# A change to a kernel

A Trainium2 kernel in Tile. Each change is traced through the code before it is run; then its result is given, and at the end why.

## The inputs

From the reference program:

~~~python
D_MODEL = 1024
BATCH = 1
SEQ = 1024
DEPTH = 1
PLE_DIM = 256
HEAD_DIM = 64
FOX_HEADS = 8
SB_HEADS = 8
FOX_WIDTH = FOX_HEADS * HEAD_DIM
SB_WIDTH = SB_HEADS * HEAD_DIM
D_FF = 2816
Q_BLOCK = 128
EPS = 1e-6
FORGET_BIAS_INIT = 2.0
IN_SIZES = (FOX_WIDTH, FOX_WIDTH, FOX_WIDTH, FOX_HEADS, SB_WIDTH, SB_WIDTH, SB_WIDTH, D_MODEL, D_MODEL)
IN_WIDTH = 3 * FOX_WIDTH + FOX_HEADS + 3 * SB_WIDTH + 2 * D_MODEL
kernel_name = "hybrid_fox_stickbreak_macaron_ple"
_drawn_inputs = setup_inputs
def setup_inputs(seed: int = 0) -> dict:
    key = jax.random.key(seed)
    ks = jax.random.split(key, 24)
    def w(k, shape, fan_in):
        return jax.random.normal(k, shape, jnp.float32) * (fan_in ** -0.5)
    def gain(k, shape):
        return 1.0 + 0.05 * jax.random.normal(k, shape, jnp.float32)
    L = DEPTH
    return {
        "x": jax.random.normal(ks[0], (BATCH, SEQ, D_MODEL), jnp.float32),
        "p": jax.random.normal(ks[1], (DEPTH, BATCH, SEQ, PLE_DIM), jnp.float32),
        "ffn1_norm": gain(ks[2], (L, D_MODEL)),
        "ffn1_w_gate": w(ks[3], (L, D_MODEL, D_FF), D_MODEL),
        "ffn1_w_up": w(ks[4], (L, D_MODEL, D_FF), D_MODEL),
        "ffn1_w_down": w(ks[5], (L, D_FF, D_MODEL), D_FF),
        "mix_norm": gain(ks[6], (L, D_MODEL)),
        "w_in": w(ks[7], (L, D_MODEL, IN_WIDTH), D_MODEL),
        "forget_bias": FORGET_BIAS_INIT + 0.1 * jax.random.normal(ks[8], (L, FOX_HEADS), jnp.float32),
        "q_norm": gain(ks[9], (L, HEAD_DIM)),
        "k_norm": gain(ks[10], (L, HEAD_DIM)),
        "w_branch_fox": w(ks[11], (L, FOX_WIDTH, D_MODEL), FOX_WIDTH),
        "w_branch_sb": w(ks[12], (L, SB_WIDTH, D_MODEL), SB_WIDTH),
        "w_out": w(ks[13], (L, D_MODEL, D_MODEL), D_MODEL),
        "ffn2_norm": gain(ks[14], (L, D_MODEL)),
        "ffn2_w_gate": w(ks[15], (L, D_MODEL, D_FF), D_MODEL),
        "ffn2_w_up": w(ks[16], (L, D_MODEL, D_FF), D_MODEL),
        "ffn2_w_down": w(ks[17], (L, D_FF, D_MODEL), D_FF),
        "ple_norm": gain(ks[18], (L, D_MODEL)),
        "w_ple_gate": w(ks[19], (L, D_MODEL, D_MODEL), D_MODEL),
        "w_ple_proj": w(ks[20], (L, PLE_DIM, D_MODEL), PLE_DIM),
    }
def setup_inputs(seed=0):
    import zlib
    import numpy as np
    out = dict(_drawn_inputs(seed))
    spreads = {}
    factors = {'ffn1_norm': 2.688,
     'forget_bias': 33.536,
     'q_norm': 7.221,
     'k_norm': 7.121,
     'ffn2_norm': 3.37,
     'ple_norm': 56.208}
    for name, (base, spread) in spreads.items():
        noise = np.random.default_rng([zlib.crc32(name.encode()), seed]).standard_normal(out[name].shape)
        drawn = base * np.exp(spread * noise) if base else spread * noise
        out[name] = __import__('jax').numpy.asarray(drawn.astype(out[name].dtype))
    for name, factor in factors.items():
        out[name] = (out[name] * factor).astype(out[name].dtype)
    return out
~~~

## The kernel

This version passes the check below. Parts that the changes do not touch are left out, as marked.

~~~python
from contextlib import ExitStack
from itertools import chain as seq, islice
import types
import concourse.bass as bass
import concourse.tile as tile
from concourse import mybir
from concourse._compat import with_exitstack
from concourse.masks import make_identity
F32 = mybir.dt.float32
F32R = mybir.dt.float32r
BF16 = mybir.dt.bfloat16
AF = mybir.ActivationFunctionType
# ... lines 13 to 15 left out
P = 128
S = 1024
D = 1024
FF = 2816
KD = D // P
NT = S // P
NF = FF // 256
HD = 64
NH = 8
EPS = 1e-6
# ... lines 26 to 37 left out
):
    nc = tc.nc
    cp = ctx.enter_context(tc.tile_pool(name="const", bufs=1))
    st = ctx.enter_context(tc.tile_pool(name="stats", bufs=4))
    sb = ctx.enter_context(tc.tile_pool(name="sb", bufs=2))
    pp = ctx.enter_context(tc.tile_pool(name="pp", bufs=2, space=bass.MemoryType.PSUM))
    dp = ctx.enter_context(tc.tile_pool(name="dram", bufs=1, space=bass.MemoryType.DRAM))
# ... lines 45 to 48 left out
    def slot(tag, shape, dt=F32):
        pad = -shape[-1] % 16
        t = sb.tile([*shape[:-1], shape[-1] + pad], dt, tag=tag, bufs=BUFS[tag], name=nm(tag))
        return t[:, :, :shape[-1]] if pad else t
    def stat(shape, tag, bufs=4):
        return st.tile(shape, F32, tag=tag, bufs=bufs, name=nm(tag))
    ring = [0, 0, 0]
    def bank(tag):
        return pp.tile([P, 512], F32, tag=tag, bufs=PSUM[tag], name=nm("ps"))
# ... lines 58 to 63 left out
    last = {}
    manual = [False]
    def pe(ins):
        order("pe", ins)
# ... lines 68 to 71 left out
        last[key] = ins
    def f(ap):
        return ap.bitcast(F32)
    def run(steps):
        for _ in steps:
            pass
    def weave(steps, side):
        done = 0
        for _ in steps:
# ... lines 81 to 84 left out
    def split(hi, lo, src, eng_hi, eng_lo, ordered=False):
# ... lines 86 to 92 left out
    def wraw_load(pieces, nk, n, tag="RAW"):
        raw = slot(tag, [P, nk, n])
        c = 0
        for src in pieces:
# ... lines 97 to 100 left out
    def wsplit(raw, nk, n, tags=("WH", "WL"), eng_lo=nc.gpsimd):
# ... lines 102 to 107 left out
    def wlow(raw, hi, nk, n, tag, eng_lo=nc.gpsimd):
# ... lines 109 to 130 left out
    ones1 = cp.tile([P, 1], F32, name="ones1")
    nc.vector.memset(ones1[:], 1.0)
    gains = cp.tile([P, 4, KD], F32, name="gains")
    for i, gain in enumerate((ffn1_norm, mix_norm, ffn2_norm, ple_norm)):
        nc.scalar.dma_start(gains[:, i, :], gain[0])
    xd = dp.tile([KD, P, S], F32, name="x_mid")
    pd = dp.tile([KD, P, S], F32, name="p_proj")
    yd = dp.tile([8, 2, P, S], F32, name="y_pairs")
# ... lines 139 to 192 stand in the diff
    def load_res(X, src, half, b):
        nc.sync.dma_start(X[half][:, 4 * b:4 * b + 4, :], src[4 * b:4 * b + 4, :, half * 512:half * 512 + 512].rearrange("k p n -> p k n"))
# ... lines 195 to 227 stand in the diff
            norm_sq(N[0], t)
# ... lines 229 to 276 stand in the diff
        eng.tensor_add(s12[:, 0, :], g1[:, 1, :], g2[:, 1, :])
        eng.tensor_sub(s12[:, 1, :], s12[:, 0, :], g1[:, 0, :])
        eng.tensor_sub(s34[:, 0, :], g1[:, 0, :], g1[:, 1, :])
        eng.tensor_sub(s34[:, 1, :], g2[:, 0, :], s12[:, 1, :])
# ... lines 281 to 283 left out
    def make_down(wdown, hid, chunks, scale, sum_tags):
        D_ = {}
        OP = {}
        A_ = {}
# ... lines 288 to 312 left out
        def load_hid(c, i, held=None):
            raw = A_[c, i] = []
# ... lines 315 to 330 left out
        def prep(c, i):
            wt = D_[c, *((0, 0), (1, 0), ("t2",), ("t1",), (1, 1), (0, 1), (1, 0))[i]]
            for which, src in ((1, wt), (0, A_.pop((c, i), ()))):
                k = 0
                for s in src:
                    k = operand(c, i, which, k, s)
            if c + 1 < len(chunks):
                if i == 3:
                    wd_block(c + 1, 0, 0, ("WH", "WH"))
                    wd_block(c + 1, 1, 0, (("RAW", "RAW"), ("WL", "WL"))[(c + 1) % 2])
                elif i == 5:
                    wd_block(c + 1, 0, 1, ("T", "T"))
                    wd_block(c + 1, 1, 1, ("T", "T"))
            if c and i < 2 or i in (3, 4):
                wd_sums(c, (1, 2, None, 3, 4)[i])
        def product(c, i, X):
            g = 0 if i in (0, 2, 5, 6) else 1
            fresh = i in (0, 1, 3)
            if fresh:
                groups[g] = [bank(t) for t in (("sc", "sc", "sc", "av"), ("pt", "pf", "pt", "pf"))[g]]
            act, wt = OP.pop((c, i))
            nk = chunks[c][1] - chunks[c][0]
            half, d = PR[i][2]
            def matmuls(t):
                n = 0
                for a, b in ((0, 0), (0, 1), (1, 0)):
                    for k in range(nk):
                        pe(nc.tensor.matmul(groups[g][t][:], wt[:, b, k, t * P:(t + 1) * P], act[:, a, k, :], start=(fresh and n == 0), stop=(i in (6, 1, 4) and n == 3 * nk - 1), skip_group_check=True))
                        n += 1
            def evict(t):
                xs = X[half][:, d * 4 + t, :]
                if scale == 1.0:
                    nc.vector.tensor_add(xs, groups[g][t][:], xs)
                else:
                    nc.vector.scalar_tensor_tensor(xs, groups[g][t][:], scale, xs, ALU.mult, ALU.add)
# ... lines 366 to 372 stand in the diff
        return seqn + [(n, 1), (n - 1, 4), (n, 2), (n, 6), (n, 5), (n, 7), (n - 1, 3), (n, 3), (n, 4)]
    def make_up(N, src, nm_, tags, first_fn, first_done=None, over=None):
        B = {}
        W, hls, E = {}, {}, {}
        turns = {"hl": 0}
        def load(n):
            W[n] = {"r": [slot(t, [P, 4, 256]) for t in tags["raw"].get(n, (("WH", "WH"), ("KH", "KL"))[n % 2])]}
            for kh in range(2):
                nc.sync.dma_start(W[n]["r"][kh][:], src(n)[:, 4 * kh:4 * kh + 4, :])
        def part(n, m):
            r = W[n]["r"]
            one, two = slice(0, P), slice(P, 256)
            if m in (6, 7):
                return W[n]["s"][:, 7 - m]
# ... lines 387 to 407 stand in the diff
            W[n]["s"] = slot(tags["sum"].get(n, "RAW"), [P, 2, 4, P])
            a11, a21, a22, s3, s2 = part(n, 1), part(n, 5), part(n, 4), part(n, 7), part(n, 6)
            eng.tensor_sub(s3, a11, a21)
            eng.tensor_add(a21, a21, a22)
            eng.tensor_sub(s2, a21, a11)
        def last_sum(n, eng=nc.gpsimd):
            eng.tensor_sub(part(n, 2), part(n, 2), part(n, 6))
        def prep(n, m, eng=nc.vector):
            if m == (2 if n == 3 else 1) and n > 2:
# ... lines 417 to 423 stand in the diff
                last_sum(n)
            if m == 3:
                if n + 2 < nm_:
                    load(n + 2)
# ... lines 428 to 510 stand in the diff
                for q in range(4):
                    combo_s(q, 7)
            elif s == 2:
                last_sum(1, nc.vector)
                last_sum(2, nc.vector)
            if 1 < s < 6:
# ... lines 517 to 523 stand in the diff
        LA = 4
        nm_ = 2 * NF
        seqn = up_order(nm_)
        U = make_up(N, lambda n: wsrc[n % 2][:, :, n // 2 * 256:n // 2 * 256 + 256], nm_, tags, AF.Silu)
        E = U.E
        def evict(n, m, ps):
# ... lines 530 to 532 left out
            e1, e2 = E[n]
# ... lines 534 to 567 left out
        with tc.manual_schedule():
            U.evict = evict
            entry(U)
            for s, (n, m) in enumerate(seqn):
# ... lines 572 to 577 left out
                if s + LA < len(seqn):
                    if seqn[s + LA] == (nm_ - 2, 3):
                        down.wd_block(0, 0, 0, ("WH", "WH"))
                        down.load_hid(0, 0)
                if (n, m) == (nm_ - 1, 7):
                    down.wd_block(0, 1, 0, ("RAW", "RAW"))
                    down.load_hid(0, 1)
                    down.prep(0, 0)
                elif (n, m) == (nm_ - 1, 3):
                    down.wd_block(0, 0, 1, ("T", "T"))
                    down.wd_block(0, 1, 1, ("T", "T"))
            down.load_hid(0, 2)
            X = [slot("X", [P, KD, 512]) for _ in range(2)]
            def load_resid(half):
                for b in range(2):
                    load_res(X, resid, half, b)
            load_resid(0)
            steps = [(c, i) for c in range(len(down.chunks)) for i in range(7)]
            for s, (c, i) in enumerate(steps):
                if s and s + 2 < len(steps):
                    down.load_hid(*steps[s + 2])
                if s != 1 and s + 1 < len(steps):
                    down.prep(*steps[s + 1])
                matmuls, evict_down = down.product(c, i, X)
# ... lines 602 to 613 left out
                final = c == len(down.chunks) - 1
# ... lines 615 to 623 left out
    def wload_nat(w, cols, tags=(("WH", "WL"), ("WH", "WL")), eng_lo=nc.gpsimd):
# ... lines 625 to 628 left out
    hT = []
# ... lines 630 to 663 left out
    def v_units(col, extra, cell, new_bank=fill_bank):
        n = 256 + extra
        add_load(cell, lambda: mix_nat([(col, col + n)], NAT))
        def unit(t):
# ... lines 668 to 673 left out
            src = ps[:, :256].rearrange("p (h d) -> p h d", h=4)
# ... lines 675 to 678 left out
    def fox_qk_units(pair, cell, tags=NAT, sq_tag="PT", new_bank=fill_bank):
        add_load(cell, lambda: mix_nat([(FQ + pair * P, FQ + pair * P + P), (FK + pair * P, FK + pair * P + P)], tags))
        def unit(t):
# ... lines 682 to 689 left out
            src = ps[:, :256].rearrange("p (s h d) -> p s h d", s=2, h=2)
# ... lines 691 to 703 left out
    def fill_stacks(stacks, ps, cs, gain=None):
        Q, KH, KL = stacks
# ... lines 706 to 712 left out
        for dst, src in ((Q[a, cs], KH[a, cs]), (Q[b, cs], KL[a, cs]), (KH[a, cs], KH[b, cs]), (KL[a, cs], KL[b, cs])):
# ... lines 714 to 751 left out
    def p_units(d, pT, new_bank):
        cell = {}
        add_load(cell, lambda: wload([kp(w_ple_proj[0])[:, :, d * 512:d * 512 + 512]], 2, 512))
        def fetch():
            weights(cell, 1)
            for k in range(2):
                pT[k] = slot("RAW", [P, S])
                nc.sync.dma_start(pT[k][:], p[0, 0, k * P:(k + 1) * P, :])
            return
            yield
# ... lines 762 to 785 left out
    def forget_logs(wk):
# ... lines 787 to 791 left out
        e, d, s, s2, acc = (wk[:, i, :] for i in range(5))
        nc.scalar.activation(e, y, AF.Abs)
        nc.scalar.activation(e, e, AF.Exp, scale=-1.0)
# ... lines 795 to 814 left out
        ps = [bank("sc"), bank("sc")]
# ... lines 816 to 828 left out
    def pop(upto=None):
        n = 1 + (len(pend) > 5)
        while pend and (n if upto is None else pend[0][:2] <= upto):
            pend.pop(0)[2]()
            n -= 1
# ... lines 834 to 837 left out
    def scores(step, fill):
        step["pr"] = []
        Q, KH, KL = step["st"]["st"]
        fox = step["fox"]
        def row(i):
# ... lines 843 to 845 left out
            T = slot("T", [P, S])
# ... lines 847 to 900 left out
    def apply(step, fill):
# ... lines 902 to 904 left out
        av = bank("av")
        pts = {}
        def transposes(kpair):
# ... lines 908 to 915 left out
            pt = slot("PT", [P, 2, 512], F32R)
            high = nc.scalar.copy(pt[:, 0, :width], ps[:, :width])
# ... lines 918 to 920 left out
            def low():
                ins = nc.vector.tensor_sub(pt[:, 1, :width], ps[:, :width], f(pt[:, 0, :width]))
                if not step["fox"]:
                    order("dve", ins)
            return low
        def values(kpair):
            pt = pts[kpair]
# ... lines 928 to 939 left out
        def turn_and_scan(kpair):
            low = transposes(kpair)
# ... lines 942 to 959 left out
        Y = step["y"]
# ... lines 961 to 963 left out
        def add():
# ... lines 965 to 981 left out
    def mix_start():
# ... lines 983 to 987 left out
        pieces = [[kp(win)[:, 4 * kh:4 * kh + 4, a:a + n] for a, n in cols] for cols in (((FV + 256, 256 + NH),), ((FQ + q0, P), (FK + q0, P))) for kh in range(2)]
        raws = {}
        N, Xs = [], []
        def gate_out(n, i, e):
            nc.sync.dma_start(gd[2 * n + i].rearrange("p (h n) -> p h n", h=2), e[:])
        def load_qk(i):
            if i == 0:
                raws["qk"] = [wraw_load(pieces[2 + kh], 4, 256, ("KH", "KL")[kh]) for kh in range(2)]
# ... lines 996 to 1003 stand in the diff
            if m == 1:
                E[n] = [slot(t, [P, 2, 512]) for t in ("GF", "RN")]
            e1, e2 = E[n]
            if m == 1:
                nc.scalar.copy(e1[:, 0, :], ps[:])
            elif m == 6:
                nc.scalar.copy(e1[:, 1, :], ps[:])
            elif m == 7:
                nc.scalar.copy(e2[:, 1, :], ps[:])
                nc.vector.tensor_add(e2[:, 1, :], e2[:, 1, :], F.bank_of[n, "d"][:])
                nc.scalar.activation(e2[:, 1, :], e2[:, 1, :], AF.Sigmoid)
            elif m == 2:
                nc.vector.tensor_add(e1[:, 0, :], e1[:, 0, :], ps[:])
            elif m == 3:
                nc.vector.tensor_add(e1[:, 1, :], e1[:, 1, :], ps[:])
                nc.scalar.activation(e1[:], e1[:], AF.Sigmoid)
                gate_out(n, 0, e1)
            elif m == 4:
                nc.scalar.activation(e2[:, 0, :], ps[:], AF.Sigmoid)
                gate_out(n, 1, e2)
        F.evict = evict
# ... lines 1025 to 1031 stand in the diff
            L = len(seqn)
            for s, (n, m) in enumerate(seqn):
                evict(n, m, F.product(n, m))
                F.begin(s)
                if s + 4 < L:
                    F.prep(*seqn[s + 4])
                if s == L - 16:
                    raws["v"] = [wraw_load(pieces[kh], 4, 256 + NH, "PT") for kh in range(2)]
                elif s == L - 5:
                    mx["v"]["w"] = [wsplit(raws["v"][kh], 4, 256 + NH, ("T", "WL")) for kh in range(2)]
                elif s == L - 2:
                    mx["qk"]["w"] = [wsplit(raws["qk"][kh], 4, 256, tags[kh]) for kh in range(2)]
# ... lines 1044 to 1050 stand in the diff
    def attention():
        fox_pairs = FOX_PAIRS
        vf1, vf0, vs0, vs1 = mx["v"], {}, {}, {}
        qk = [mx["qk"]] + [{} for _ in range(3)]
        stacks = [{} for _ in range(16)]
# ... lines 1056 to 1076 left out
        wk = slot("KL", [P, 6, NT * NH])
        sums = forget_logs(wk)
# ... lines 1079 to 1156 left out
        for half in range(2):
# ... lines 1158 to 1181 left out
    def fox_branch_units():
        cells = [{} for _ in range(5)]
        for m in range(5):
            add_load(cells[m], lambda m=m: wload([kp(w_branch_fox[0])[:, :, m * P:(m + 1) * P]], 4, P))
        def unit(m, half):
            if half == 0:
                A.append(slot(("Q", "KH", "KL", "Y", "GF")[m], [P, S]))
            a = A[m]
            ps = bank("pf")
            yield from branch_steps(ps, 0, m, half, weights(cells[m]))
            gated(a[:, half * 512:half * 512 + 512], ps, 0, m, half)
        return [(12 * 0.216, unit(m, half)) for m in range(5) for half in range(2)]
    X = [slot("X", [P, KD, 512]) for _ in range(2)]
    N = []
    xs = x[0].rearrange("(k p) n -> k p n", p=P)
    def first_entry(F):
        def load_x(half):
            for k in range(KD):
# ... lines 1200 to 1251 stand in the diff
    nc.sync.dma_start(gqk[HD:P, :], k_norm[0].unsqueeze(1))
    nc.vector.tensor_scalar(gqk[0:HD, :], gqk[0:HD, :], HD ** -0.5, None, ALU.mult)
    attention()
    od = dp.tile([4, P, 7, 512], F32, name="branch_sums")
    xm = dp.tile([KD, P, S], F32, name="x_mix")
    xe = dp.tile([KD, P, S], F32, name="x_end")
    for m in range(5, KD):
        w = wload([kp(w_branch_fox[0])[:, :, m * P:(m + 1) * P]], 4, P)
        A.append(slot(("RN", "Q", "KH")[m - 5], [P, S]))
        for half in range(2):
            ps = bank(("sc", "sc", "sc", "pf", "pt", "pf")[2 * (m - 5) + half])
            run(branch_steps(ps, 0, m, half, w))
            gated(A[m][:, half * 512:half * 512 + 512], ps, 0, m, half)
    oproj = make_down(w_out[0].rearrange("(j k p) n -> k p j n", k=2, p=P), od, [(0, 4)], 1.0, ("WH", "PT"))
    Xm = [slot("X", [P, KD, 512]) for _ in range(2)]
    gs = {}
    def load_gate(m):
        gs[m] = slot(("T", "T", "T", "T", "KL", "Q", "T", "T")[m], [P, 2, 512])
        nc.sync.dma_start(gs[m][:], gd[KD + m].rearrange("p (h n) -> p h n", h=2))
        if KD + m in raw_gates:
            nc.scalar.activation(gs[m][:], gs[m][:], AF.Sigmoid)
    load_gate(0)
    w = wload([kp(w_branch_sb[0])[:, :, 0:P]], 4, P)
    for m in range(KD):
        nw = None
        if m + 1 < KD:
            load_gate(m + 1)
            nw = wload([kp(w_branch_sb[0])[:, :, (m + 1) * P:(m + 2) * P]], 4, P)
        if 1 < m < 6:
            load_res(Xm, xd, *((0, 0), (0, 1), (1, 1), (1, 0))[m - 2])
        if m == 4:
            oproj.wd_block(0, 0, 0, ("Y", "Y"))
        elif m == 6:
            oproj.prep(0, 0)
        elif m == 7:
            oproj.wd_block(0, 1, 0, ("RAW", "RAW"))
        g = gs[m]
        for half in range(2):
# ... lines 1290 to 1299 left out
    N = []
    def second_entry(F):
# ... lines 1302 to 1308 left out
        for i in range(7):
# ... lines 1310 to 1313 left out
            matmuls, evict = oproj.product(0, i, Xm)
            if i == 0:
                for t in range(4):
                    matmuls(t)
                oproj.wd_sums(0, 1)
                oproj.wd_sums(0, 2)
                oproj.prep(0, 2)
# ... lines 1321 to 1327 stand in the diff
                up_step(N, Xm, xm, F, i, t)
        up_first(N, F)
# ... lines 1330 to 1356 stand in the diff
            if m == 1:
                nc.scalar.copy(e1[:, 0, :], ps[:])
            elif m == 6:
                nc.scalar.copy(e1[:, 1, :], ps[:])
            elif m == 7:
                nc.scalar.copy(e2[:, 1, :], ps[:])
# ... lines 1363 to 1403 stand in the diff
        "forget_bias", "q_norm", "k_norm", "w_branch_fox", "w_branch_sb", "w_out", "ffn2_norm",
        "ffn2_w_gate", "ffn2_w_up", "ffn2_w_down", "ple_norm", "w_ple_gate", "w_ple_proj"]
_OUTS = [((1, 1024, 1024), "float32")]
def kernel(**inputs):
# ... lines 1408 to 1414 left out
    for name in _INS:
# ... lines 1416 to 1418 left out
        elif name in ("ffn1_norm", "mix_norm", "ffn2_norm", "ple_norm"):
# ... lines 1420 to 1422 left out
        args.append(nc.dram_tensor(f"in_{name}_dram", a.shape, _mybir.dt.from_np(a.dtype), kind="ExternalInput").ap())
    for i, (shape, dtype) in enumerate(_OUTS):
        dt = _mybir.dt.from_np(_np.dtype(dtype))
        args.append(nc.dram_tensor(f"out_{i}_dram", shape, dt, kind="ExternalOutput").ap())
# ... lines 1427 to 1431 left out
~~~

## The check

Each version is built for the chip and then run in the instruction-level simulator with its race detector on. The run must end, and the outputs must be finite and agree with the reference within bounds. A version can fail by a data race, a semaphore race, a deadlock, NaN or inf, wrong values, a read of memory that it has not written, or a refusal by the build. The simulator fills memory that was never written with NaN and refuses most reads of bytes that still belong to an earlier tile. Tile gives a tile its slot at its first write; tiles of one tag take their slots in the order in which the code first writes them, while other ready work may be reordered; a deadlock over slots is found when the kernel is built. The race detector takes semaphore waits and drains, with what follows from them, as order. Queue order serves between TensorE's matmuls and transposes, except in the row-tile case below; on another engine it does not order a compute instruction's write after an earlier compute instruction's read, whatever the distance. It also counts as data races, when nothing orders them, two engines on one PSUM bank and 32-partition quadrant, reads included; two matmuls from different row tiles of one tiling mode into one bank and quadrant; and two Pool instructions in which different Q7 cores both read or both write the same 16 partitions, the cores being counted from each operand's start partition. A wait on an engine's compute instruction covers its earlier compute instructions. Most reads of SBUF or PSUM bytes last written under another tensor's name are refused, padding included.

## Change 1, to the kernel above

~~~diff
--- before.py
+++ after.py
@@ -139,54 +139,54 @@
     gd = dp.tile([16, P, S], F32, name="gates")
     fd = dp.tile([NH, S], F32, name="forget_sums")
     ad = [dp.tile([NF, P, 7, 512], F32, name=f"hidden_{i}") for i in range(2)]
-    def norm_begin(X, i, tags):
-        return {"x": X, "g": gains[:, i, :], "tags": tags, "s": {}}
-    def norm_at(N, k):
-        if "w" in N:
-            i, j = k % 4, k // 4
-            if i not in N["w"]:
-                N["w"][i] = slot(N["tags"][i], [P, 2, 512])
-            return N["w"][i][:, j, :]
-        i, j = divmod(k, 2)
-        if i not in N["s"]:
-            N["s"][i] = slot(N["tags"][i], [P, 2, 512])
-        return N["s"][i][:, j, :]
-    def norm_sq(N, k, eng=nc.gpsimd):
-        d = norm_at(N, k)
+    def scratch():
+        return {"t": [slot("PT", [P, 2, 512]) for _ in range(2)], "n": 0}
+    def norm_begin(X, i, half, q, tags=("Q", "Q", "KH", "KH")):
+        return {"x": X, "g": gains[:, i, :], "half": half, "q": q, "tags": tags, "w": {}}
+    def norm_sq(N, k, eng=nc.gpsimd, ps=None):
+        q = N["q"]
+        if ps is None and "acc" not in N:
+            d = N["acc"] = q["t"][0][:, N["half"], :]
+            nc.scalar.activation(d, N["x"][:, k, :], AF.Square, scale=D ** -0.5)
+            return
+        q["n"] += 1
+        d = q["t"][1][:, q["n"] % 2, :]
         nc.scalar.activation(d, N["x"][:, k, :], AF.Square, scale=D ** -0.5)
-        if "acc" in N:
+        if ps is None:
             eng.tensor_add(N["acc"], N["acc"], d)
-        else:
-            N["acc"] = d
+            return
+        for t in range(4):
+            pe(nc.tensor.matmul(ps[:, t:t + 1], d[:, t * P:(t + 1) * P], ones1[:], start=(k == 0 and t == 0), stop=(k == KD - 1), skip_group_check=True))
     def norm_sum(N, ps):
         acc = N.pop("acc")
         for t in range(4):
             pe(nc.tensor.matmul(ps[:, t:t + 1], acc[:, t * P:(t + 1) * P], ones1[:], start=True, stop=True))
+        norm_pow(N, ps)
+    def norm_pow(N, ps):
         rs = N["r"] = stat([P, 4], "rs")
-        nc.vector.tensor_scalar(rs[:], ps[:, 0:4], EPS, None, ALU.add)
+        nc.scalar.activation(rs[:], ps[:, 0:4], AF.Copy, bias=EPS)
         nc.gpsimd.tensor_tensor(rs[:], rs[:], mhalf[:, 0:4], ALU.pow)
     def norm_row(N, ps):
         rs = N.pop("r")
         for t in range(4):
             pe(nc.tensor.transpose(ps[:, t * P:(t + 1) * P], rs[:, t:t + 1].broadcast_to([P, P]), identf[:]))
         N["row"] = ps
+    def norm_at(N, k):
+        if N["half"] == 0:
+            return N["x"][:, k, :]
+        i, j = k % 4, k // 4
+        if i not in N["w"]:
+            N["w"][i] = slot(N["tags"][i], [P, 2, 512])
+        return N["w"][i][:, j, :]
     def norm_mul(N, k):
         nc.vector.scalar_tensor_tensor(norm_at(N, k), N["x"][:, k, :], N["g"][:, k:k + 1], N["row"][:], ALU.mult, ALU.mult)
     def norm_high(N, k):
         if "B" not in N:
             N["B"] = [slot("H", [P, 2, 4, 512], F32R) for _ in range(2)]
-        nc.scalar.copy(N["B"][k // 4][:, 0, k % 4, :], norm_at(N, k))
+        nc.scalar.copy(N["B"][k // 4][:, 0, k % 4, :], N["x"][:, k, :])
     def norm_low(N, k, eng=nc.vector):
         B = N["B"][k // 4]
-        eng.tensor_sub(B[:, 1, k % 4, :], norm_at(N, k), f(B[:, 0, k % 4, :]))
-    zero = []
-    def busy(src=None):
-        if src is None:
-            zero.append(slot("T", [P, P]))
-            nc.vector.memset(zero[0][:], 0.0)
-            zero.append(bank("av"))
-            return
-        pe(nc.tensor.matmul(zero[1][:], zero[0][:], src, start=True, stop=True))
+        eng.tensor_sub(B[:, 1, k % 4, :], N["x"][:, k, :], f(B[:, 0, k % 4, :]))
     def finished(X, dst, half, k):
         if k % 2:
             nc.sync.dma_start(dst[k - 1:k + 1, :, half * 512:half * 512 + 512].rearrange("k p n -> p k n"), X[half][:, k - 1:k + 1, :])
@@ -195,33 +195,34 @@
     def products(F):
         ps = F.product(1, 1)
         F.evict(1, 1, ps)
-        F.sums(1, nc.vector)
-        F.b(3)
         ps = F.product(1, 2)
-        F.prep(1, 5)
+        F.t(0)
+        F.t(1)
+        F.l(0)
+        F.evict(1, 2, ps)
         F.prep(2, 1)
-        F.evict(1, 2, ps)
-        for k in range(4):
-            F.t(k)
-            if k:
-                F.l(k - 1)
-                F.u(k - 1, nc.gpsimd)
+        F.t(2)
+        F.l(1)
+        F.t(3)
+        F.l(2)
         F.l(3)
-        F.u(3, nc.gpsimd)
+        F.prep(2, 2)
         F.plain(0, 1)
         for k in range(4):
-            F.v(k)
-            F.s(k, 6)
-        F.prep(2, 2)
+            F.u(k)
+            if k:
+                F.s(k - 1, 6)
         F.plain(1, 1)
+        F.s(3, 6)
         F.prep(1, 6)
-    def up_begin(N, X, gi, F, i, tags):
+    def up_begin(N, X, gi, F, i):
         if not N:
-            N.append(norm_begin(X[0], gi, tags[0]))
-            N.append(norm_begin(X[1], gi, tags[1]))
-            N[1]["w"] = {}
-        if i == 6:
+            q = scratch()
+            N.extend(norm_begin(X[half], gi, half, q) for half in range(2))
+        if i == 4:
             F.load(0)
+        elif i == 5:
+            F.load(1)
     def up_step(N, X, dst, F, i, t):
         if i == 1:
             finished(X, dst, 0, t)
@@ -229,48 +230,56 @@
         elif i == 4:
             finished(X, dst, 0, 4 + t)
             norm_sq(N[0], 4 + t, nc.vector if t == 3 else nc.gpsimd)
+            if t == 3:
+                F.prep(0, 1)
+                F.prep(0, 2)
         elif i == 5:
             if t == 0:
                 norm_sum(N[0], bank("pt"))
-            elif t == 1:
+            elif t == 2:
                 norm_row(N[0], bank("pf"))
-            for k in ((), (0, 1), (2, 3, 4), (5, 6, 7))[t]:
+            for k in ((), (), (0, 1, 2, 3), (4, 5, 6))[t]:
                 norm_mul(N[0], k)
             finished(X, dst, 1, 4 + t)
             norm_sq(N[1], 4 + t)
         elif i == 6:
             finished(X, dst, 1, t)
-            if t == 2:
-                F.prep(0, 1)
-            for k in ((0, 1), (2, 3, 4), (5, 6), (7,))[t]:
+            if t == 0:
+                norm_mul(N[0], 7)
+            for k in ((0, 1, 2), (3, 4), (5, 6), (7,))[t]:
                 norm_high(N[0], k)
             norm_sq(N[1], t, nc.vector if t == 3 else nc.gpsimd)
-            for k in ((0, 1), (2, 3, 4), (5, 6), (7,))[t]:
-                norm_low(N[0], k, nc.gpsimd if k in (4, 5) else nc.vector)
+            for k in ((0, 1, 2), (3, 4), (5, 6), (7,))[t]:
+                norm_low(N[0], k)
     def up_first(N, F):
-        F.load(1)
-        F.prep(0, 2)
+        F.load(2)
         F.plain(0, 0, (0,))
         norm_sum(N[1], bank("sc"))
         F.prep(0, 5)
-        F.prep(0, 4, nc.gpsimd)
+        F.prep(0, 4)
+        F.prep(1, 1)
+        F.prep(1, 2)
+        F.sums(1, nc.vector)
         F.plain(0, 0, (1,))
         norm_row(N[1], bank("av"))
+        F.prep(1, 5)
+        F.plain(1, 0)
+        combos(F)
+        products(F)
+    def combos(F):
         F.a(0)
-        F.plain(1, 0, (0,))
+        F.b(0, nc.gpsimd)
         F.a(1)
-        F.b(0)
-        F.prep(1, 1)
-        F.load(2)
-        F.plain(1, 0, (1,))
+        F.b(1, nc.gpsimd)
         F.a(2)
-        F.b(1)
-        F.prep(1, 2)
+        F.b(2, nc.gpsimd)
         F.a(3)
-        F.b(2)
-        products(F)
-    HOMES = {"12": "X", 3: ("T",) * 4, 5: "H", 6: "H", 7: "X", 4: "X"}
-    UP_TAGS = {"raw": {0: ("RAW", "RAW"), 1: ("WH", "WH"), 2: ("RAW", "RAW"), 3: ("WH", "WH"), 4: ("KH", "KL")}, "sum": {1: "WH", 2: "KL", 3: "KL"}, "w": ("Q", "Q", "KH", "KH"), "hl": ("WL", "WL", "WL", "KL") + ("PT",) * 4 + ("WL", "WL", "WL", "PT"), "B": HOMES}
+        for k in range(3):
+            F.b(k)
+        F.b(3, nc.vector)
+        F.b(3)
+    HOMES = {"12": ("T",) * 4, 3: "H", 5: "X", 6: "H", 7: ("T",) * 4, 4: "X"}
+    UP_TAGS = {"raw": {0: ("GF", "RN"), 1: ("WH", "WH"), 2: ("RAW", "RAW"), 3: ("WH", "WH"), 4: ("KH", "KL")}, "sum": {1: "WH", 2: "KL", 3: "KL"}, "hl": ("WL", "WL", "WL", "KL") + ("PT",) * 4 + ("WL", "WL", "WL", "PT"), "B": HOMES}
     PR = ((0, 0, (0, 0)), (1, 1, (0, 0)), (4, 2, (0, 1)), (3, 3, (1, 1)), (6, 4, (0, 1)), (5, 5, (1, 1)), (2, 6, (1, 0)))
     def block_sums(out, g1, g2, tags, eng=nc.gpsimd):
         s12, s34 = (slot(t, [P, 2, 512]) for t in tags)
@@ -366,7 +375,7 @@
             return matmuls, evict
         return types.SimpleNamespace(wd_block=wd_block, wd_sums=wd_sums, load_hid=load_hid, operand=operand, prep=prep, product=product, chunks=chunks)
     def up_order(nm_):
-        seqn = [(1, 5), (2, 1), (1, 6), (2, 2), (1, 7), (2, 6), (2, 5), (1, 3), (2, 7), (1, 4)]
+        seqn = [(2, 1), (1, 5), (2, 2), (1, 6), (1, 7), (2, 6), (2, 5), (1, 3), (2, 7), (1, 4)]
         for n in range(3, nm_ - 1):
             seqn += [(n, 1), (n - 1, 4), (n, 2), (n - 1, 3), (n, 6), (n, 5), (n, 7)]
         n = nm_ - 1
@@ -387,21 +396,21 @@
             return {1: r[0][:, :, one], 5: r[0][:, :, two], 2: r[1][:, :, one], 3: r[1][:, :, one], 4: r[1][:, :, two]}[m]
         def plain(f_, half, parts=(0, 1), out=True):
             if parts[0] == 0:
-                bank_of["plain"] = bank(("pt", "pf")[f_])
-            ps = bank_of["plain"]
+                bank_of["plain", f_] = bank(("pt", "pf")[f_])
+            ps = bank_of["plain", f_]
             i = 12 * parts[0]
             for kh in parts:
-                hl, rb = hls[0, ((1, 2), (5, 4))[f_][kh]], B[("12", 3)[kh]] if half else N[0]["B"][kh]
+                hl, rb = hls[0, ((1, 2), (5, 4))[f_][kh]], B[("12", 3)[kh]] if half else whole(N[0]["B"][kh])
                 for a, b in ((0, 0), (1, 0), (0, 1)):
                     for k in range(4):
-                        pe(nc.tensor.matmul(ps[:], hl[:, a, k, :], right(rb, b, k), start=(i == 0), stop=(i == 23)))
+                        pe(nc.tensor.matmul(ps[:], hl[:, a, k, :], rb[b](k), start=(i == 0), stop=(i == 23)))
                         i += 1
             if i == 24 and out:
                 silu(f_, half)
         def silu(f_, half):
             if 0 not in E:
                 E[0] = [slot(t, [P, 2, 512]) for t in ("GF", "RN")]
-            nc.scalar.activation(E[0][f_][:, half, :], bank_of.pop("plain")[:], first_fn)
+            nc.scalar.activation(E[0][f_][:, half, :], bank_of.pop(("plain", f_))[:], first_fn)
             if first_done is not None and half:
                 first_done(0, f_, E[0][f_])
         def sums(n, eng=nc.gpsimd):
@@ -417,7 +426,7 @@
                 sums(n, nc.vector if n == 3 else nc.gpsimd)
             k = turns["hl"]
             turns["hl"] += 1
-            tag = tags["hl"][k] if k < len(tags["hl"]) else ("WL", "WL", "WL", "Q", "Q", "PT")[k % 6]
+            tag = tags["hl"][k] if k < len(tags["hl"]) else tags.get("cycle", ("WL", "WL", "WL", "Q", "Q", "PT"))[k % 6]
             hl = hls[n, m] = slot(tag, [P, 2, 4, P], F32R)
             split(hl[:, 0], hl[:, 1], part(n, m), nc.scalar, eng)
             if m == 2 and n > 2:
@@ -428,83 +437,77 @@
                 elif over is not None:
                     over(n + 2 - nm_)
         bank_of = {}
-        def product(n, m):
+        def product(n, m, cols=slice(0, 512)):
             key = (n, {1: "b", 6: "b", 7: "b", 4: "b", 2: "a", 5: "d", 3: "d"}[m])
             if m in (1, 2, 5):
                 bank_of[key] = bank({"b": "sc", "a": "pt", "d": "pf"}[key[1]])
             ps = bank_of[key]
             first, final = m in (1, 2, 5), m in (4, 2, 3)
-            hl = hls.pop((n, m))
+            hl = hls[n, m]
+            if cols.stop == 512:
+                del hls[n, m]
             i = 0
             for a, b in ((0, 0), (0, 1), (1, 0)):
                 for k in range(4):
-                    pe(nc.tensor.matmul(ps[:], hl[:, a, k, :], rhs(m, b, k), start=(first and i == 0), stop=(final and i == 11), skip_group_check=True))
+                    pe(nc.tensor.matmul(ps[:, cols], hl[:, a, k, :], B[m][b](k)[:, cols], start=(first and i == 0), stop=(final and i == 11), skip_group_check=True))
                     i += 1
             return ps
-        def rhs(m, b, k):
-            return right(B[m], b, k)
+        def whole(t):
+            return lambda k: t[:, 0, k, :], lambda k: t[:, 1, k, :]
         def home(m):
             tag = tags["B"][m]
             if isinstance(tag, str):
-                return slot(tag, [P, 2, 4, 512], F32R)
-            return [slot(t, [P, 2, 512], F32R) for t in tag]
-        def right(t, b, k):
-            if isinstance(t, list):
-                return t[2 * b + k // 2][:, k % 2, :]
-            return t[:, b, k, :]
+                return whole(slot(tag, [P, 2, 4, 512], F32R))
+            t = [slot(x_, [P, 2, 512], F32R) for x_ in tag]
+            return lambda k: t[k // 2][:, k % 2, :], lambda k: t[2 + k // 2][:, k % 2, :]
+        def xk(half, k):
+            return norm_at(N[half], k)
         def high(m, k, src):
-            nc.scalar.copy(right(B[m], 0, k), src)
+            nc.scalar.copy(B[m][0](k), src)
         def low(m, k, src, eng=nc.vector):
-            eng.tensor_sub(right(B[m], 1, k), src, f(right(B[m], 0, k)))
-        t1s = {}
-        def t1(k):
-            if "t1" in tags:
-                if not t1s:
-                    t1s[0] = slot(tags["t1"], [P, 4, 512])
-                return t1s[0][:, k, :]
-            if k // 2 not in t1s:
-                t1s[k // 2] = slot(("RN", "GF")[k // 2], [P, 2, 512])
-            return t1s[k // 2][:, k % 2, :]
-        def wk(k, i):
-            return N[1]["w"][k][:, i, :]
+            eng.tensor_sub(B[m][1](k), src, f(B[m][0](k)))
         def combo_a(k):
             if k == 0:
-                B[1], B[2] = N[0]["B"]
+                B[1], B[2] = (whole(t) for t in N[0]["B"])
                 B[3] = home(3)
                 B["12"] = home("12")
             norm_mul(N[1], k)
             norm_mul(N[1], k + 4)
-            high("12", k, wk(k, 0))
-            high(3, k, wk(k, 1))
-        def combo_b(k):
-            low("12", k, wk(k, 0))
-            low(3, k, wk(k, 1), nc.gpsimd)
+            high("12", k, xk(1, k))
+            high(3, k, xk(1, k + 4))
+        def combo_b(k, eng=None):
+            if eng is not None:
+                low("12", k, xk(1, k), eng)
+            else:
+                low(3, k, xk(1, k + 4))
         def combo_t(k):
             if k == 0:
                 B[5] = home(5)
-            d = t1(k)
-            nc.vector.tensor_sub(d, wk(k, 0), f(right(B[1], 0, k)))
-            nc.vector.tensor_sub(d, d, f(right(B[1], 1, k)))
-            high(5, k, d)
+            nc.vector.tensor_sub(xk(0, k), xk(1, k), xk(0, k))
+            high(5, k, xk(0, k))
         def combo_l(k):
-            low(5, k, t1(k))
-        def combo_u(k, eng=nc.vector):
-            eng.tensor_sub(wk(k, 0), wk(k, 1), wk(k, 0))
-        def combo_v(k):
-            nc.vector.tensor_sub(wk(k, 1), wk(k, 1), t1(k))
+            low(5, k, xk(0, k))
+        def combo_u(k):
+            nc.vector.tensor_sub(xk(1, k), xk(1, k + 4), xk(1, k))
+            nc.vector.tensor_sub(xk(1, k + 4), xk(1, k + 4), xk(0, k))
+            if k == 0:
+                B[6] = home(6)
+            high(6, k, xk(1, k + 4))
         def combo_s(k, m):
+            if m == 6:
+                low(6, k, xk(1, k + 4))
+                return
             if k == 0:
-                B[m] = home(m)
-            high(m, k, wk(k, 7 - m))
-            low(m, k, wk(k, 7 - m))
+                B[7] = home(7)
+            high(7, k, xk(1, k))
+            low(7, k, xk(1, k))
         def combo_d(k):
-            nc.vector.tensor_sub(wk(k, 0), f(right(B[2], 0, k)), wk(k, 1))
-            nc.vector.tensor_add(wk(k, 0), wk(k, 0), f(right(B[2], 1, k)))
+            nc.vector.tensor_sub(xk(1, k), xk(0, k + 4), xk(1, k + 4))
         def combo_e(k):
             if k == 0:
                 B[4] = home(4)
-            high(4, k, wk(k, 0))
-            low(4, k, wk(k, 0))
+            high(4, k, xk(1, k))
+            low(4, k, xk(1, k))
         def begin(s):
             if s == 0:
                 sums(2, nc.vector)
@@ -517,7 +520,7 @@
                 combo_d(s - 2)
             if 2 < s < 7:
                 combo_e(s - 3)
-        return types.SimpleNamespace(a=combo_a, b=combo_b, t=combo_t, l=combo_l, u=combo_u, v=combo_v, s=combo_s, load=load, prep=prep, sums=sums, last_sum=last_sum, plain=plain, silu=silu, product=product, begin=begin, E=E, B=B, bank_of=bank_of)
+        return types.SimpleNamespace(a=combo_a, b=combo_b, t=combo_t, l=combo_l, u=combo_u, s=combo_s, load=load, prep=prep, sums=sums, last_sum=last_sum, plain=plain, silu=silu, product=product, begin=begin, E=E, B=B, bank_of=bank_of)
     def ffn(N, wg, wu, wd, resid, hid, tags, entry, tail):
         wsrc = [kp(w[0]) for w in (wg, wu)]
         wdown = wd[0].rearrange("(j k p) n -> k p j n", k=2, p=P)
@@ -996,8 +999,8 @@
         cycle = ("WL", "WL", "WL", "Q", "Q", "PT")
         hl = ["WL", "WL", "WL", "KL"] + ["PT"] * 4 + ["WL", "WL", "WL", "PT"]
         hl += [cycle[k % 6] for k in range(12, 7 * NG - 6)] + ["WL", "WH", "WH", "Q"]
-        tags_g = {"raw": UP_TAGS["raw"], "sum": UP_TAGS["sum"], "w": UP_TAGS["w"], "hl": hl, "t1": "X",
-                  "B": {"12": "H", 3: "H", 5: ("Y", "Y", "T", "T"), 6: ("T",) * 4, 7: "X", 4: "X"}}
+        tags_g = {"raw": UP_TAGS["raw"], "sum": UP_TAGS["sum"], "hl": hl,
+                  "B": {"12": "H", 3: "H", 5: "X", 6: ("T",) * 4, 7: ("T", "T", "Y", "Y"), 4: "X"}}
         F = make_up(N, lambda n: kp(win)[:, :, GFOX + n * 256:GFOX + n * 256 + 256], NG, tags_g, AF.Sigmoid, gate_out, load_qk)
         E = F.E
         def evict(n, m, ps):
@@ -1025,7 +1028,7 @@
         def begin(i, X):
             if not Xs:
                 Xs.extend(X)
-            up_begin(N, X, 1, F, i, (("WL", "WL", "WL", "WH"), UP_TAGS["w"]))
+            up_begin(N, X, 1, F, i)
         def end():
             up_first(N, F)
             seqn = up_order(NG)
@@ -1044,7 +1047,7 @@
             for cell in loads[:2]:
                 cell[1] = None
             B0, B1 = N[0]["B"], (F.B["12"], F.B[3])
-            hT.extend([lambda a, k: B0[k // 4][:, a, k % 4, :], lambda a, k: B1[k // 4][:, a, k % 4, :]])
+            hT.extend([lambda a, k: B0[k // 4][:, a, k % 4, :], lambda a, k: B1[k // 4][a](k % 4)])
             for _, g in mx["u1"]:
                 run(g)
         return types.SimpleNamespace(begin=begin, step=lambda i, t: up_step(N, Xs, xd, F, i, t), end=end)
@@ -1200,52 +1203,60 @@
                 nc.sync.dma_start(X[half][:, k, :], xs[k, :, half * 512:half * 512 + 512])
         load_x(0)
         nc.scalar.activation(stat([P, 1], "ss")[:], mhalf[:, 0:1], AF.Silu)
-        busy()
         F.load(0)
         load_x(1)
         F.load(1)
-        N.append(norm_begin(X[0], 0, ("PT", "WL", "WL", "PT")))
-        N.append(norm_begin(X[1], 0, ("Q", "Q", "KH", "KL")))
-        N[1]["w"] = {}
+        q = scratch()
+        N.append(norm_begin(X[0], 0, 0, scratch()))
+        N.append(norm_begin(X[1], 0, 1, q, ("Q", "Q", "KH", "KL")))
+        ps = bank("sc")
         for k in range(KD):
-            norm_sq(N[0], k, nc.vector)
-            busy(X[0][:, k, :])
-        norm_sum(N[0], bank("pt"))
-        norm_row(N[0], bank("pf"))
+            norm_sq(N[0], k, ps=ps)
+        norm_pow(N[0], ps)
+        norm_row(N[0], bank("av"))
+        F.prep(0, 1)
         for k in range(4):
             norm_mul(N[0], k)
             norm_high(N[0], k)
-        F.prep(0, 1)
-        for k in range(4):
-            norm_low(N[0], k)
-        for k in range(4, 8):
-            norm_mul(N[0], k)
-            norm_high(N[0], k)
+        F.prep(0, 5)
+        norm_mul(N[0], 4)
+        norm_high(N[0], 4)
+        norm_low(N[0], 0)
+        norm_mul(N[0], 5)
+        norm_high(N[0], 5)
+        norm_low(N[0], 1)
+        norm_sq(N[1], 0)
+        norm_sq(N[1], 1)
+        norm_mul(N[0], 6)
+        norm_high(N[0], 6)
+        norm_low(N[0], 2)
+        norm_mul(N[0], 7)
+        norm_high(N[0], 7)
+        norm_low(N[0], 3)
         F.prep(0, 2)
-        for k in range(4, 8):
-            norm_low(N[0], k, nc.gpsimd if k in (5, 7) else nc.vector)
-        F.prep(0, 5)
-        F.plain(0, 0, (0,))
+        norm_sq(N[1], 2)
+        norm_low(N[0], 4)
+        norm_low(N[0], 5)
+        norm_sq(N[1], 3)
         F.prep(0, 4)
-        for k in range(KD):
-            norm_sq(N[1], k, nc.vector if k > 5 else nc.gpsimd)
+        norm_low(N[0], 6)
+        norm_low(N[0], 7)
+        for k in range(4, KD):
+            norm_sq(N[1], k)
+        F.plain(0, 0, (0,), False)
+        F.plain(1, 0, (0,), False)
         F.plain(0, 0, (1,))
-        F.plain(1, 0, (0,))
         norm_sum(N[1], bank("sc"))
         F.prep(1, 1)
+        F.prep(1, 2)
+        F.sums(1, nc.vector)
         F.plain(1, 0, (1,))
         norm_row(N[1], bank("av"))
-        F.a(0)
-        F.a(1)
-        F.b(0)
-        F.prep(1, 2)
+        F.prep(1, 5)
         F.load(2)
-        F.a(2)
-        F.b(1)
-        F.a(3)
-        F.b(2)
+        combos(F)
         products(F)
-    tags = {"raw": {1: ("KH", "KL")}, "sum": {}, "w": ("Q", "Q", "KH", "KL"), "hl": ("WL", "WL", "WL", "WH") + ("PT",) * 4 + ("WL", "WL", "WL", "PT"), "B": HOMES}
+    tags = {"raw": {1: ("KH", "KL")}, "sum": {}, "hl": ("WL", "WL", "WL", "WH") + ("PT",) * 4 + ("WL", "WL", "WL", "PT"), "B": HOMES}
     ffn(N, ffn1_w_gate, ffn1_w_up, ffn1_w_down, xs, ad[0], tags, first_entry, mix_start())
     gqk = cp.tile([P, 1], F32, name="gqk")
     nc.sync.dma_start(gqk[0:HD, :], q_norm[0].unsqueeze(1))
@@ -1321,7 +1332,7 @@
                 for t in range(4):
                     evict(t)
                 continue
-            up_begin(N, Xm, 2, F, i, (("WL", "Y", "WL", "WL"), UP_TAGS["w"]))
+            up_begin(N, Xm, 2, F, i)
             for t in range(4):
                 matmuls(t)
                 evict(t)
@@ -1330,27 +1341,36 @@
     def ple_start():
         N, Xs, T = [], [], {}
         todo = [(0, 0), (0, 1), (1, 1), (1, 0), (2, 1), (3, 0), (3, 1), (2, 0)]
-        tags_p = {"raw": UP_TAGS["raw"], "sum": UP_TAGS["sum"], "w": UP_TAGS["w"], "hl": UP_TAGS["hl"], "t1": "X",
-                  "B": {"12": "H", 3: "H", 5: ("T",) * 4, 6: "X", 7: "X", 4: "H"}}
+        tags_p = {"raw": UP_TAGS["raw"], "sum": UP_TAGS["sum"], "hl": UP_TAGS["hl"], "cycle": ("WL", "WL", "WL", "PT", "PT", "PT"),
+                  "B": {"12": "H", 3: "H", 5: "X", 6: ("T",) * 4, 7: "H", 4: "X"}}
+        lag = []
         def fetch():
             if todo:
                 n, i = todo.pop(0)
-                r = T[n, i] = [slot(t, [P, 2, 512]) for t in (("KH", "KH") if (n, i) == (2, 0) else ("T", "Y"))]
+                tag = "KH" if (n, i) == (2, 0) else ("Y", "T")[len(T) % 2]
+                r = T[n, i] = [slot(tag, [P, 2, 512]) for _ in range(2)]
                 for t, src in zip(r, (pd, xe)):
                     nc.sync.dma_start(t[:], src[2 * n + i].rearrange("p (h n) -> p h n", h=2))
-        def finish(n, i, e, hs=slice(0, 2), eng=nc.gpsimd, more=True):
-            pt, xt = T[n, i]
-            eng.tensor_mul(e[:, hs], e[:, hs], pt[:, hs])
-            eng.tensor_add(e[:, hs], e[:, hs], xt[:, hs])
-            nc.sync.dma_start(out[0, (2 * n + i) * P:(2 * n + i + 1) * P, :].rearrange("p (h n) -> p h n", h=2)[:, hs], e[:, hs])
-            if more:
-                fetch()
-                if (n, i) == (2, 1):
+        def finish(n, i, e, h=slice(0, 2), cols=slice(0, 512), more=True):
+            def work():
+                pt, xt = T[n, i]
+                nc.vector.tensor_mul(e[:, h, cols], e[:, h, cols], pt[:, h, cols])
+                nc.vector.tensor_add(e[:, h, cols], e[:, h, cols], xt[:, h, cols])
+                nc.sync.dma_start(out[0, (2 * n + i) * P:(2 * n + i + 1) * P, :].rearrange("p (h n) -> p h n", h=2)[:, h, cols], e[:, h, cols])
+                if more:
                     fetch()
+                    if (n, i) == (2, 1):
+                        fetch()
+            lag.append(work)
+        def catch_up():
+            while lag:
+                lag.pop(0)()
         F = make_up(N, lambda n: kp(w_ple_gate[0])[:, :, n * 256:n * 256 + 256], 4, tags_p, AF.Sigmoid, finish)
         E = F.E
         h0, h1 = slice(0, 1), slice(1, 2)
         def evict(n, m, ps):
+            done = lag[:]
+            lag.clear()
             if m == 1:
                 E[n] = [slot(t, [P, 2, 512]) for t in ("GF", "RN")]
             e1, e2 = E[n]
@@ -1363,41 +1383,46 @@
                 nc.vector.tensor_add(e2[:, 1, :], e2[:, 1, :], F.bank_of[n, "d"][:])
                 nc.scalar.activation(e2[:, 1, :], e2[:, 1, :], AF.Sigmoid)
                 if n == 3:
-                    finish(n, 1, e2, h1, nc.vector, False)
+                    finish(n, 1, e2, h1, more=False)
             elif m == 2:
                 nc.vector.tensor_add(e1[:, 0, :], e1[:, 0, :], ps[:])
                 if n == 3:
                     nc.scalar.activation(e1[:, 0, :], e1[:, 0, :], AF.Sigmoid)
-                    finish(n, 0, e1, h0, nc.vector, False)
+                    finish(n, 0, e1, h0, more=False)
             elif m == 3:
                 nc.vector.tensor_add(e1[:, 1, :], e1[:, 1, :], ps[:])
-                if n == 3:
-                    nc.scalar.activation(e1[:, 1, :], e1[:, 1, :], AF.Sigmoid)
-                    finish(n, 0, e1, h1, nc.vector, False)
-                else:
-                    nc.scalar.activation(e1[:], e1[:], AF.Sigmoid)
-                    finish(n, 0, e1)
-            elif m == 4:
+                hs = h1 if n == 3 else slice(0, 2)
+                nc.scalar.activation(e1[:, hs], e1[:, hs], AF.Sigmoid)
+                finish(n, 0, e1, hs, more=n < 3)
+            elif m == 4 and n < 3:
                 nc.scalar.activation(e2[:, 0, :], ps[:], AF.Sigmoid)
-                if n == 3:
-                    finish(n, 1, e2, h0, nc.vector, False)
-                else:
-                    finish(n, 1, e2)
+                finish(n, 1, e2)
+            for work in done:
+                work()
         F.evict = evict
+        def last(ps, cols):
+            e2 = E[3][1]
+            nc.scalar.activation(e2[:, 0, cols], ps[:, cols], AF.Sigmoid)
+            finish(3, 1, e2, h0, cols, False)
         def begin(i, X):
             if not Xs:
                 Xs.extend(X)
-            up_begin(N, X, 3, F, i, (("WL", "WL", "WL", "WH"), UP_TAGS["w"]))
+            up_begin(N, X, 3, F, i)
         def end():
             fetch()
             fetch()
             up_first(N, F)
             seqn = up_order(4)
-            for s, (n, m) in enumerate(seqn):
+            for s, (n, m) in enumerate(seqn[:-1]):
                 evict(n, m, F.product(n, m))
                 F.begin(s)
                 if s + 4 < len(seqn):
                     F.prep(*seqn[s + 4])
+            for cols in (slice(0, 256), slice(256, 512)):
+                ps = F.product(3, 4, cols)
+                catch_up()
+                last(ps, cols)
+            catch_up()
         return types.SimpleNamespace(begin=begin, step=lambda i, t: up_step(N, Xs, xe, F, i, t), end=end)
     ffn(N, ffn2_w_gate, ffn2_w_up, ffn2_w_down, xm, ad[1], UP_TAGS, second_entry, ple_start())
 _INS = ["x", "p", "ffn1_norm", "ffn1_w_gate", "ffn1_w_up", "ffn1_w_down", "mix_norm", "w_in",
~~~

### Trace

1. Hunks in order.
- Norm helpers: `scratch` takes two PT tiles. `norm_sq` may accumulate in PSUM. `norm_pow` moves the EPS add to ScalarE. `norm_at` returns `N["x"][:, k, :]` for half 0, so X[0] is overwritten. `busy` and `zero` go.
- `products`, `up_begin`, `up_step`, `up_first`, `combos`: new order. HOMES moves "12" and 7 to T, 3 to H, 5 to X; 4 stays in X. Raw 0 goes to GF/RN.
- `up_order`: (2,1) now precedes (1,5).
- `plain` keys its bank by `f_`. `product` gains `cols`. B entries become pairs of functions.
- `combo_*`: t1 disappears; `xk(0, k)` (X[0]) and `xk(1, k)` are worked in place.
- Mix tags, `hT`, `first_entry`, second entry: new calls and homes.
- PLE: lagged `finish`, last product in two column halves.

2. First entry, sum of squares in PSUM. For k=0, t=0, `start` is true and clears the bits of the bank. For t=1..3 the bits of those columns are clear, so the matmuls overwrite. For k=1..7 they add. The Trainium skill's PSUM page allows exactly this: `first_mm` once, disjoint columns. All four columns close at k=7. `d` is written by ScalarE into `q["t"][1]` before its matmul, alternating j=1,0,1. The operands are [128,128] and `ones1` [128,1], both F32. This is sound.

3. Does `AF.Copy, bias=EPS` alter values? The bias is an immediate added in the affine step. The pow stays on Pool, on `rs` in SBUF, so Pool reads no PSUM.

4. Is X[0] lost while a DMA still needs it? `finished(X, dst, 0, ...)` runs at i=1 and i=4, and `norm_mul(N[0], k)` starts at i=5, t=2. Tile orders the write after the DMA read, and the residual is reloaded by `load_res` from DRAM. Row 7 is multiplied at i=6, t=0, and split at t=3. The sum of squares for half 0 ends at i=4. This closes.

5. Algebra of the in-place forms. Let a_k and c_k be the lower and upper rows of half 1, and p_k and r_k those of half 0. `combo_t` puts a-p in `xk(0, k)`. `combo_u` puts c-a in `xk(1, k)`, then c-(a-p) in `xk(1, k+4)`. `combo_d` puts r-c+a-p in `xk(1, k)`. The old code gave t1=a-p, u=c-a, v=c-t1, d=r-v: the same. `combo_t(0)` overwrites p_0 only after `norm_high` and `norm_low` have filled B[1]. `combo_u` overwrites a_k after `F.b(k, nc.gpsimd)` or `F.b(3, nc.vector)` has read it. The rows r_k, which are X[0][:, 4:8], survive until `combo_d`. That lifetime is new.

6. Order of preps. `products` and `up_first` prepare (1,5), (2,1), (2,2), (1,6), the first four of `seqn`. Then `s + 4` gives (1,7) at s=0, after `sums(1, nc.vector)`, and (1,3) at s=3, after `last_sum` at s=2. B[7] is filled at s=1, and its product (1,7) is at s=4. B[4] is complete at s=6, and (1,4) is at s=9. Every operand has a writer before its reader.

7. PSUM. `norm_row(N[0])` uses av in the first entry, N[1] takes av later, after the eight `norm_mul(N[0], ...)`. `plain` holds pt and pf, one key each, popped by `silu`. No lost bank shows.

8. The X tag. How many X tiles are live at once? A tile is [P, 8, 512] fp32, 16 KiB per partition. In order of first write: X[0], X[1], B[5], B[4].
- X[1] is last read by `norm_mul(N[1], k + 4)` in `F.a(3)`, before `products`. B[5], first written by `high(5, 0, ...)` in `combo_t(0)`, can have that slot.
- B[5] is read by product (n,5) for every n, so it stays live to the end of the sequence.
- B[4] is first written in `combo_e(0)`, at s=3: `if 2 < s < 7: combo_e(s - 3)`.
- X[0] is read by `nc.vector.tensor_sub(xk(1, k), xk(0, k + 4), xk(1, k + 4))`. `if 1 < s < 6: combo_d(s - 2)` gives d(0) at s=2, d(1) at s=3, d(2) at s=4, d(3) at s=5. At s=3 the code has issued d(0), d(1), e(0).
So at B[4]'s first write X[0] still has the readers d(2) and d(3). X[0], B[5] and B[4] must be held together: three slots.

9. Has the passing code three X slots? `BUFS` is left out, so the number is not printed. The old homes need only two. In the old ffn, "12" follows X[0], 7 follows X[1], and 4 follows "12", whose last reader `plain(1, 1)` is over. In the old gates, t1 follows X[0], 7 follows X[1], and 4 follows t1, last read in `combo_v`. There the old code put B[5] in `("Y", "Y", "T", "T")`, which a third 16 KiB X slot would have made needless. The steady state of the new homes, 5 and 4, is also two. Two is the likely count, by inference.

10. With two slots, trace s=3. ScalarE reaches `high(4, 0, xk(1, 0))` and needs a slot; it must await X[0]'s release, which depends on `combo_d(3)` on VectorE. VectorE has d(1), then `low(4, 0, ...)`, which reads the high part that ScalarE has not written; d(2) and d(3) stand behind it. ScalarE waits for d(3), d(3) stands behind low(4,0), low(4,0) waits for ScalarE. The code lies inside `tc.manual_schedule()`, whose name suggests the written order is kept. If d(2) and d(3) could be moved ahead, the cycle would open: they depend on nothing of B[4].

11. Do the other homes have the same fault? In the ffn, T for 7 follows "12", which `plain(1, 1)` finished reading before s=1. B[6] in H is a fourth H tile, as before. In PLE, 7 in H follows "12". Only 4 in X is requested before its predecessor is finished, and the gates and PLE tables repeat it.

12. PLE tail. Does `last(ps, cols)` read the bank while TensorE writes the second half? `F.product(3, 4, cols)` for 256:512 is issued after the first `last`. Tile serialises two engines on one bank, so the second half waits. `hls[n, m]` is kept for the first half because `cols.stop` is 256. Each `finish` writes disjoint output columns. This is safe.

13. Weighing. Values, preps, PSUM flags and tail hold. The one serious place is B[4]'s first write at s=3 while X[0] is still read at s=4 and s=5 and B[5] holds the other slot. It is first met in the first FFN, and the build would find it. Two things remain open: the unseen X count, and how strictly the written order is kept. The forecast is a deadlock over X slots.

Verdict before the run: it deadlocks (chance of passing: 41 in 100).

### Result

The version deadlocked.

~~~text
DeadlockException: Deadlock detected!
Tile KL_70_567 (needed by I-569, InstDMACopy from kernel.py::390) is waiting for a slot of tag 'KL' of pool 'sb' (bufs=2); all of that tag's slots are held by KL_42_344, KL_7_128.
Tile X_67_560 (needed by I-561, InstTensorCopy from kernel.py::466) is waiting for a slot of tag 'X' of pool 'sb' (bufs=2); all of that tag's slots are held by X_1_101, X_47_383.
If the tiles on a line above must be live at the same time, raise bufs= for their tag or give some of them another tag.
  line 1452, in kernel: with _tile.TileContext(nc) as tc:
~~~

## Trying a fix

Steps 8 and 10 found it; the message confirms two X slots. X_67_560 is B[4]; the holders are X_1_101, X[0], and X_47_383, B[5]. KL_70_567, likely `load(3)`, waits behind this stall. The readers `combo_d(2)` and `combo_d(3)` must precede `combo_e(0)`.

~~~diff
--- before.py
+++ after.py
@@ -517,6 +517,7 @@
                 last_sum(1, nc.vector)
                 last_sum(2, nc.vector)
-            if 1 < s < 6:
-                combo_d(s - 2)
+            if 1 < s < 4:
+                combo_d(2 * s - 4)
+                combo_d(2 * s - 3)
             if 2 < s < 7:
                 combo_e(s - 3)
~~~

All four `combo_d` calls now come before B[4]'s first write, so X[0] can be released without ScalarE's `high(4, 0, ...)`. Their inputs are ready: B[7] has read the differences at s=1. `combo_e` keeps its steps, so the Q, KH and KL tiles are released where they were. The gates and PLE share `begin`, so they are mended too. The risk is a second fault in later tables, which the build has not reached. Chance of passing: 66 in 100.

The patched version passed the check.

The run confirms that putting all four `combo_d` calls before `combo_e(0)` removes the deadlock; the patched version was not run on a chip. The patch cures the fault, giving up the spread of `combo_d` over s=2 to 5. Starting `combo_e` at s=5 is another place, untested. Of the forecast, "B[7] has read the differences at s=1" is false: `combo_s(q, 7)` runs at s=0. Tile names were matched by counting, with `nm` left out.

## Why change 1 failed

A tile takes its slot at its first write and frees it after its last access; the stated check gives the first half, and the held slots in the message agree with the second. In the passing kernel the `combo_d` and `combo_e` schedules were the same, but `combo_d` read B[2] in H and the `wk` tiles, none of them in X. The tiles that B[4] followed, "12" in the FFNs and t1 in the gates, were already finished with.

On a chip. The build stops while the instructions are being ordered, so no program exists and nothing reaches a chip.

The trace in hindsight. Steps 8 and 10 decided it and hold. One detail in step 6 is false: B[7] is filled at s=0, not s=1, since `combo_s(q, 7)` stands under `if s == 0:` after `sums(2, nc.vector)`; the step's conclusion stands, because (1,7) is multiplied only at s=4. Step 9 inferred two slots because `BUFS` is left out; the message settles it. Step 10 read the written order off the name `tc.manual_schedule()`; the reported deadlock supports that reading. Step 11's remark that the gates and PLE tables repeat the home of 4 is met by the shared `begin`, and the patched version passed whole. The trace did not foresee the KL line, a likely consequence.

To carry over. When a change lengthens a tile's life, find its new last access and compare it with the first write of the later tile that needs its slot. If no other slot of the tag can come free and that access cannot run until work needing the new tile has run, whether data or the kept order of an engine holds it back, the build deadlocks.
